# A change to a kernel

A Trainium2 kernel in Tile. Each change is traced through the code before it is run; then its result is given, and at the end why.

## The inputs

From the reference program:

~~~python
D_MODEL = 1024
BATCH = 1
SEQ = 256
DEPTH = 2
HEAD_DIM = 64
ROPE_DIM = HEAD_DIM // 4
ROPE_THETA = 500000.0
RMS_EPS = 1e-6
Q_BLOCK = 128
NEG_INF = -1e30
POS_BIG = 1e30
MOBA_HEADS = 6
MOBA_BLOCK = 256
MOBA_TOPK = 3
NSA_HEADS = 4
NSA_CMP_LEN = 32
NSA_CMP_STRIDE = 16
NSA_CMP_HIDDEN = 4 * HEAD_DIM
NSA_SLC_BLOCK = 64
NSA_SLC_TOPN = 16
NSA_WINDOW = 512
FOX_HEADS = 6
N_BRANCH = 3
MOBA_W = MOBA_HEADS * HEAD_DIM
NSA_W = NSA_HEADS * HEAD_DIM
FOX_W = FOX_HEADS * HEAD_DIM
IN_SPLITS = (MOBA_W,) * 4 + (NSA_W,) + (HEAD_DIM,) * 6 + (3 * NSA_HEADS, NSA_W) + (FOX_W,) * 3 + (FOX_HEADS, FOX_W, N_BRANCH * D_MODEL)
IN_COLS = sum(IN_SPLITS)
ATTN_SCALE = HEAD_DIM ** -0.5
kernel_name = "hybrid_moba_nsa_fox_gated"
_drawn_inputs = setup_inputs
def setup_inputs(seed: int = 0) -> dict:
    key = jax.random.key(seed)
    ks = jax.random.split(key, 16)
    f32 = jnp.float32
    def nrm(k, shape, scale):
        return jax.random.normal(k, shape, f32) * scale
    cmp_in = NSA_CMP_LEN * HEAD_DIM
    return {
        'x': nrm(ks[0], (BATCH, SEQ, D_MODEL), 1.0),
        'norm_g': 1.0 + nrm(ks[1], (DEPTH, D_MODEL), 0.02),
        'w_in': nrm(ks[2], (DEPTH, D_MODEL, IN_COLS), D_MODEL ** -0.5),
        'b_f': 3.0 + nrm(ks[3], (DEPTH, FOX_HEADS), 0.5),
        'b_gate': nrm(ks[4], (DEPTH, N_BRANCH * D_MODEL), 0.01),
        'moba_qk_g': 1.0 + nrm(ks[5], (DEPTH, 2, HEAD_DIM), 0.02),
        'nsa_q_g': 1.0 + nrm(ks[6], (DEPTH, HEAD_DIM), 0.02),
        'nsa_k_g': 1.0 + nrm(ks[7], (DEPTH, 3, HEAD_DIM), 0.02),
        'fox_qk_g': 1.0 + nrm(ks[8], (DEPTH, 2, HEAD_DIM), 0.02),
        'cmp_pe': nrm(ks[9], (DEPTH, 2, NSA_CMP_LEN, HEAD_DIM), 0.1),
        'cmp_w1': nrm(ks[10], (DEPTH, 2, cmp_in, NSA_CMP_HIDDEN), cmp_in ** -0.5),
        'cmp_w2': nrm(ks[11], (DEPTH, 2, NSA_CMP_HIDDEN, HEAD_DIM), NSA_CMP_HIDDEN ** -0.5),
        'w_up_moba': nrm(ks[12], (DEPTH, MOBA_W, D_MODEL), MOBA_W ** -0.5),
        'w_up_nsa': nrm(ks[13], (DEPTH, NSA_W, D_MODEL), NSA_W ** -0.5),
        'w_up_fox': nrm(ks[14], (DEPTH, FOX_W, D_MODEL), FOX_W ** -0.5),
        'w_out': nrm(ks[15], (DEPTH, D_MODEL, D_MODEL), D_MODEL ** -0.5),
    }
def setup_inputs(seed=0):
    import zlib
    import numpy as np
    out = dict(_drawn_inputs(seed))
    spreads = {}
    factors = {'norm_g': 6.865,
     'b_gate': 8.0,
     'moba_qk_g': 8.0,
     'nsa_q_g': 8.0,
     'nsa_k_g': 8.0,
     'fox_qk_g': 8.0,
     'cmp_pe': 4.179}
    for name, (base, spread) in spreads.items():
        noise = np.random.default_rng([zlib.crc32(name.encode()), seed]).standard_normal(out[name].shape)
        drawn = base * np.exp(spread * noise) if base else spread * noise
        out[name] = __import__('jax').numpy.asarray(drawn.astype(out[name].dtype))
    for name, factor in factors.items():
        out[name] = (out[name] * factor).astype(out[name].dtype)
    return out
~~~

## The kernel

This version passes the check below. Parts that the changes do not touch are left out, as marked.

~~~python
from contextlib import ExitStack
import numpy as np
import concourse.bass as bass
import concourse.tile as tile
from concourse import mybir
from concourse._compat import with_exitstack
F32 = mybir.dt.float32
F32R = mybir.dt.float32r
AF = mybir.ActivationFunctionType
ALU = mybir.AluOpType
AX = mybir.AxisListType
PSUM = bass.MemoryType.PSUM
S, D, L, HD = 256, 1024, 2, 64
KD = D // 128
NT = S // 128
# ... lines 16 to 18 left out
MH, NH, FH = 6, 4, 6
CL, CS, CH = 32, 16, 256
NCMP = (S - CL) // CS + 1
NEG = -1e30
BIG = 3e38
C_MQ, C_MK, C_MV, C_MZ = 0, 384, 768, 1152
C_NQ, C_KW = 1536, 2048
C_FQ, C_FK, C_FV, C_FF = 2444, 2828, 3212, 3596
C_GL = 3986
K_TRI, K_MASK, K_CMASK, K_CM01 = 0, 128, 384, 448
K_COS, K_SIN, K_CROPE, K_SEL, K_E = 512, 544, 576, 608, 640
# ... lines 30 to 54 left out
    for kv in range(2):
        for part in range(2):
# ... lines 57 to 60 left out
    return np.eye(128, dtype=np.float32), k
@with_exitstack
def trunk(ctx, tc, x, norm_g, w_in, b_f, b_gate, moba_qk_g, nsa_q_g, nsa_k_g, fox_qk_g,
# ... lines 64 to 69 stand in the diff
    wst = ctx.enter_context(tc.tile_pool(name="wst", bufs=2))
    wsp = ctx.enter_context(tc.tile_pool(name="wsp", bufs=6))
    wk = ctx.enter_context(tc.tile_pool(name="wk", bufs=2))
    sm = ctx.enter_context(tc.tile_pool(name="sm", bufs=2))
    pacc = ctx.enter_context(tc.tile_pool(name="pacc", bufs=4, space=PSUM))
# ... lines 75 to 93 left out
    zer = const.tile([128, 1], F32, name="zer")
# ... lines 95 to 101 left out
    def bcast(src, off, *dims):
        return bass.AP(tensor=src.tensor, offset=src.offset + off, ap=[list(d) for d in dims])
    def small_loads():
        nc.scalar.dma_start(tabs, tabs_d)
        for r0, src, n in ((0, moba_qk_g, 4), (4, nsa_q_g, 2), (6, nsa_k_g, 6), (12, fox_qk_g, 4)):
            nc.scalar.dma_start(grow[r0:r0 + n], bcast(src, 0, (HD, n), (0, 2), (1, HD)))
            nc.scalar.dma_start(gbc[:, r0:r0 + n, :], bcast(src, 0, (0, 128), (HD, n), (1, 16)))
        nc.scalar.dma_start(ncg, bcast(nsa_k_g, 0, (0, 16), (3 * HD, L), (1, HD)))
        nc.scalar.dma_start(bfb, bcast(b_f, 0, (0, 128), (FH, L), (1, FH)))
        nc.scalar.dma_start(per, cmp_pe.rearrange("l v i d -> i l v d"))
        nc.scalar.dma_start(w2s, cmp_w2.rearrange("l v (c p) d -> p l v c d", p=128))
# ... lines 113 to 116 left out
    def first_consts():
        pg = pat.tile([128, 512], F32, name="at")
        T.transpose(pg[:, 0:16], rows, ident[0:16, 0:16])
        V.tensor_copy(ngc, pg[:, 0:16])
    def late_consts():
        V.memset(ones1, 1.0)
        G.memset(zer, 0.0)
        pg = pat.tile([128, 512], F32, name="at")
# ... lines 125 to 133 left out
        G.tensor_copy(cpos, zer.to_broadcast([128, S]))
        G.tensor_copy(cneg, zer.to_broadcast([128, S]))
    nosync = mybir.DependencyInfo(mybir.DependencyClass.NoSync, mybir.DependencyReason.DATA)
# ... lines 137 to 183 stand in the diff
            if len(shape) == 3:
                return a.rearrange("p (a b) -> p a b", a=shape[1])[:, :, 0:shape[2]]
            return a[:, 0:shape[1]]
        v, y, a = tile_("rs_v"), tile_("rs_y"), tile_("rs_a")
        V.tensor_scalar(v, src, mul, EPS, op0=ALU.mult, op1=ALU.add)
        after(A.activation(y, v, AF.Ln), pre)
        A.activation(y, y, AF.Exp, scale=-0.5)
        V.scalar_tensor_tensor(a, v, -0.5, y, op0=ALU.mult, op1=ALU.mult)
        V.tensor_tensor(a, a, y, op=ALU.mult)
        V.scalar_tensor_tensor(dst, a, 1.5, y, op0=ALU.add, op1=ALU.mult)
    def new_T():
        return [(pgs.tile([128, KD, 128], F32R, name="hT", tag="page"),
                 pgs.tile([128, KD, 128], F32R, name="lT", tag="page")) for _ in range(NT)]
    def transpose_split(dst, k0, blocks, gains=None):
        n = len(blocks)
        h, lo = dst[0][:, k0:k0 + n, :], dst[1][:, k0:k0 + n, :]
        ps = pat.tile([128, 512], F32, name="at")
        p3 = ps[:, 0:n * 128].rearrange("p (k c) -> p k c", k=n)
        for k in range(n):
            T.transpose(p3[:, k, :], blocks[k], ident)
        if gains is not None:
            f = wk.tile([128, 4, 128], F32, name="spl")[:, 0:n]
            V.tensor_tensor(f, p3, gains[:, :, None].to_broadcast([128, n, 128]), op=ALU.mult)
            p3 = f
        A.activation(h, p3, AF.Copy)
# ... lines 209 to 237 stand in the diff
                g = gbc[:, gain_row(key, l), :]
                rt = lay.tile([128, NT, 2, 16], F32, name="rtab_" + key)
                cv = tabs[:, K_COS:K_COS + 32].rearrange("p (t c) -> p t c", t=NT)
                sv = tabs[:, K_SIN:K_SIN + 32].rearrange("p (t c) -> p t c", t=NT)
                G.tensor_tensor(rt[:, :, 0, :], cv, g[:, None, 0:16].to_broadcast([128, NT, 16]), op=ALU.mult)
                G.tensor_tensor(rt[:, :, 1, 0:8], sv[:, :, 0:8],
                                g[:, None, 8:16].to_broadcast([128, NT, 8]), op=ALU.mult)
                G.tensor_tensor(rt[:, :, 1, 8:16], sv[:, :, 8:16],
                                g[:, None, 0:8].to_broadcast([128, NT, 8]), op=ALU.mult)
                sh["rtab"][key] = rt
        def evac(ps, t, col, n, dst):
            A.activation(dst, ps[t][:, col:col + n], AF.Copy, scale=sh["r"][:, t:t + 1])
        def sumsq(ss, ps, t, col, nh, h0=0):
            sq = wk.tile([128, 384], F32, name="sq")[:, 0:nh * HD]
            A.activation(sq, ps[t][:, col:col + nh * HD], AF.Square, scale=sh["r"][:, t:t + 1])
            V.tensor_reduce(ss[:, t, h0:h0 + nh], sq.rearrange("p (h d) -> p h d", d=HD), axis=AX.X, op=ALU.add)
        def head_factors(ss, nh):
            rr = sm.tile([128, NT, 8], F32, name="rr")[:, :, 0:nh]
            rsqrt(rr, ss[:, :, 0:nh], 1.0 / HD, (128, NT, nh))
            V.tensor_tensor(rr, rr, sh["r"][:, :, None].to_broadcast([128, NT, nh]), op=ALU.mult)
            return rr
# ... lines 259 to 268 left out
        def to_cols(q, dst, t, pairs, key):
            ps = pat.tile([128, 512], F32, name="at")
            p3 = ps[:, 0:pairs * 128].rearrange("p (k c) -> p k c", k=pairs)
            qf = q.rearrange("p h d -> p (h d)")
            for k in range(pairs):
# ... lines 274 to 312 stand in the diff
            p = wk.tile([128, 384], F32, name="p")
            pt = wk.tile([128, 384], F32, name="pt")
            for t in range(NT):
                nk = 128 * (t + 1)
                sp = ps[:, t * 128:t * 128 + nk]
                qs = slice(t * 128, (t + 1) * 128)
                T.matmul(sp, qT[lo:lo + HD, h // 2, qs], kTf(lo)[:, 0:nk], start=True, stop=not bias)
                if bias:
                    r = slice(lo, lo + 38)
                    T.matmul(sp, selr[r, h:h + 1].to_broadcast([38, 128]), cneg[r, 0:nk], start=False, stop=False)
                    T.matmul(sp, cpos[r, qs], selr[r, h:h + 1].to_broadcast([38, nk]), start=False, stop=True)
                u = wk.tile([128, 256], F32, name="u")[:, 0:nk]
                nm = sm.tile([128, 1], F32, name="nm", bufs=4)
                V.tensor_tensor_reduce(out=u, in0=sp, in1=tabs[:, K_MASK + 256 - nk:K_MASK + 256],
# ... lines 327 to 356 stand in the diff
            for t in range(NT):
                o = sh["om"][t][:, 384:640].rearrange("p (h d) -> p h d", d=HD)
                g = rsum[:, t, :, None].to_broadcast([128, NH, HD])
                if first:
                    V.tensor_tensor(o, bank[:, t], g, op=ALU.mult)
                else:
                    tmp = wk.tile([128, 512], F32, name="tmp", bufs=3)
# ... lines 364 to 378 stand in the diff
            sh["kT2"] = lay.tile([128, 2, S], F32, name="kT2")
            sh["kv"] = lay.tile([128, NT, 128], F32, name="kv")
            sh["vsl"] = lay.tile([128, NT, HD], F32, name="vsl")
            ss = new_ss()
            for t in range(NT):
                evac(ps, t, 256, 128, sh["kv"][:, t, :])
                sumsq(ss, ps, t, 0, 4)
# ... lines 386 to 393 stand in the diff
            sh["ng"] = lay.tile([128, NT, 12], F32, name="ng")
            ss = new_ss()
            for t in range(NT):
                sumsq(ss, ps, t, 0, 1)
# ... lines 398 to 414 stand in the diff
            for v in range(2):
                zf = wk.tile([128, 16, 16], F32, name="zf", bufs=1)
                V.tensor_tensor(zf, ps[:, 0:S].rearrange("p (a b) -> p a b", b=16),
                                peT[:, l, v * 16:v * 16 + 16][:, None, :].to_broadcast([128, 16, 16]), op=ALU.add)
                for kv in range(2):
                    r = slice(kv * 64, kv * 64 + 64)
                    zh = Z[v][r, :, 2 * kv, :].rearrange("p o b -> p b o")
# ... lines 422 to 452 stand in the diff
                         tabs[0:63, K_SEL:K_SEL + 30], start=True, stop=True)
            hid = ps[:, 0:64].rearrange("p (c j) -> p c j", c=2)[:, :, 0:30]
            sg = sm.tile([128, 2, 30], F32, name="sg")
            hs = sm.tile([128, 2, 30], F32, name="hs")
            A.activation(sg, hid, AF.Exp, scale=-1.0)
# ... lines 458 to 463 stand in the diff
                    T.matmul(ps[0:NCMP, kv * HD:(kv + 1) * HD], hs[:, c, kv * NCMP:(kv + 1) * NCMP],
                             w2s[:, l, kv, c, :], start=c == 0, stop=c == 1)
            kc = sm.tile([16, 2, HD], F32, name="kc")[0:NCMP]
            vc = sm.tile([16, HD], F32, name="vc")[0:NCMP]
# ... lines 468 to 479 left out
            G.tensor_tensor(rb[:, :, 0:8], kc[:, :, 8:16], cr[:, None, 16:24].to_broadcast([NCMP, 2, 8]), op=ALU.mult)
            G.tensor_tensor(rb[:, :, 8:16], kc[:, :, 0:8], cr[:, None, 24:32].to_broadcast([NCMP, 2, 8]), op=ALU.mult)
            G.tensor_tensor(kc[:, :, 0:16], ra, rb, op=ALU.add)
            kcb = lay.tile([128, 2, 32], F32, name="kcb")
# ... lines 484 to 495 stand in the diff
            wc = lay.tile([128, NT, 4], F32, name="wc")
            for t in range(NT):
                ps = pat.tile([128, 512], F32, name="at")
# ... lines 499 to 502 left out
                uc = wk.tile([128, 4, 32], F32, name="uc")
# ... lines 504 to 506 left out
                V.tensor_tensor(uc, s3, cm[:, None, :].to_broadcast([128, 4, 32]), op=ALU.add)
                V.tensor_reduce(mc, uc, axis=AX.X, op=ALU.max)
                V.tensor_tensor(uc, uc, mc[:, :, None].to_broadcast([128, 4, 32]), op=ALU.subtract)
# ... lines 510 to 519 stand in the diff
        def fz_post():
            ps = sh["ps_fz"]
            xf = sm.tile([128, NT, FH], F32, name="xf")
# ... lines 523 to 538 left out
            V.tensor_scalar(y, d, 2.0 / 17, 2.0 / 15, op0=ALU.mult, op1=ALU.add)
            for m in (13, 11, 9, 7, 5, 3, 1):
                V.tensor_tensor(y, y, d, op=ALU.mult)
# ... lines 542 to 547 stand in the diff
            T.matmul(ps[0:FH, 128:256], y[:, 1, :], tri, start=False, stop=True)
            cs = sm.tile([FH, S], F32, name="cs", bufs=1)
            A.activation(cs, ps[0:FH, 0:S], AF.Copy, scale=1.0 / SCALE)
            V.tensor_copy(cpos[0:FH], cs)
            hi = cpos[0:FH].bitcast(F32)
            for r in (0, 64):
                if r:
                    A.activation(cpos[r:r + FH], hi, AF.Copy)
                V.tensor_tensor(cpos[r + 32:r + 32 + FH], cs, hi, op=ALU.subtract)
# ... lines 557 to 688 stand in the diff
    import concourse.bacc as bacc
    from concourse.bass_utils import run_bass_kernel_spmd
# ... lines 691 to 696 left out
    args = [nc.dram_tensor(n, a.shape, mybir.dt.from_np(a.dtype), kind="ExternalInput").ap()
            for n, a in arrays.items()]
    args.append(nc.dram_tensor("out_0_dram", (1, S, D), F32, kind="ExternalOutput").ap())
# ... lines 700 to 703 left out
~~~

## The check

Each version is built for the chip and then run in the instruction-level simulator with its race detector on. The run must end, and the outputs must be finite and agree with the reference within bounds. A version can fail by a data race, a semaphore race, a deadlock, NaN or inf, wrong values, a read of memory that it has not written, or a refusal by the build. The simulator fills memory that was never written with NaN and refuses most reads of bytes that still belong to an earlier tile. Tile gives a tile its slot at its first write; tiles of one tag take their slots in the order in which the code first writes them, while other ready work may be reordered; a deadlock over slots is found when the kernel is built.

## Change 1, to the kernel above

~~~diff
--- before.py
+++ after.py
@@ -64,6 +64,8 @@
           cmp_pe, cmp_w1, cmp_w2, w_up_moba, w_up_nsa, w_up_fox, w_out, ident_d, tabs_d, out):
     nc = tc.nc
     V, A, G, T = nc.vector, nc.scalar, nc.gpsimd, nc.tensor
+    HEADS, LAG_S, LAG_P = 2, 3.0, 1.2
+    ctx.enter_context(tc.manual_schedule(engines={mybir.EngineType.PE}))
     const = ctx.enter_context(tc.tile_pool(name="const", bufs=1))
     lay = ctx.enter_context(tc.tile_pool(name="lay", bufs=1))
     pgs = ctx.enter_context(tc.tile_pool(name="pgs", bufs=18))
@@ -137,47 +139,94 @@
     def after(i, others):
         for o in others:
             tc.add_manual_dep(i.ins, o.ins.name, nosync, reason="one table set after the other")
-    def stream(loads, n):
-        parts = []
-        per_tile = 1024 // n
-        for block in loads:
-            st = wst.tile([128, 2048], F32, name="st")
+    clock = [0.0]
+    running, waiting = [], []
+    def unit(gen, deps=(), lag=1.5, limit=None):
+        u = {"gen": gen, "deps": list(deps), "lag": lag, "limit": limit, "at": 0.0, "done": None}
+        waiting.append(u)
+        return u
+    def advance(u):
+        try:
+            u["at"] = clock[0] + next(u["gen"])
+        except StopIteration:
+            u["done"] = clock[0]
+            running.remove(u)
+    def tick(us):
+        clock[0] += us
+        for u in list(running):
+            if u["at"] <= clock[0]:
+                advance(u)
+        for u in list(waiting):
+            if any(d["done"] is None or d["done"] + u["lag"] > clock[0] for d in u["deps"]):
+                continue
+            if u["limit"] and sum(r["limit"] is not None for r in running) >= u["limit"]:
+                continue
+            waiting.remove(u)
+            running.append(u)
+            advance(u)
+    def finish(*us):
+        while any(u["done"] is None for u in us):
+            tick(0.25)
+    AHEAD = 6
+    tiles = []
+    used = [0, 0]
+    def chunk(blocks, n):
+        out_ = []
+        for block in blocks:
             kk = max(b for _, b, _ in block)
-            v = st[:, 0:kk * n].rearrange("p (k n) -> p k n", n=n)
-            for a, b, src in block:
+            st = {"block": block, "n": n, "kk": kk}
+            m = 1024 // n
+            for k in range(0, kk, m):
+                w_ = {"st": st, "k": k, "m": min(m, kk - k)}
+                tiles.append(w_)
+                out_ += [(w_, i) for i in range(w_["m"])]
+        return out_
+    def split(w_):
+        st = w_["st"]
+        n, kk = st["n"], st["kk"]
+        if "t" not in st:
+            st["t"] = wst.tile([128, 2048], F32, name="st")
+            v = st["t"][:, 0:kk * n].rearrange("p (k n) -> p k n", n=n)
+            for a, b, src in st["block"]:
                 if isinstance(src, tuple):
                     for r, s_ in src:
                         nc.sync.dma_start(v[r, a:b], s_)
                 else:
                     nc.sync.dma_start(v[:, a:b], src)
-            for k in range(0, kk, per_tile):
-                m = min(per_tile, kk - k)
-                sv = st[:, k * n:(k + m) * n]
-                wh = wsp.tile([128, 1024], F32R, name="wh")
-                wl = wsp.tile([128, 1024], F32R, name="wl")
-                h, lo = wh[:, 0:m * n], wl[:, 0:m * n]
-                A.activation(h, sv, AF.Copy)
-                V.tensor_tensor(lo, sv, h.bitcast(F32), op=ALU.subtract)
-                for i in range(m):
-                    parts.append((h[:, i * n:(i + 1) * n], lo[:, i * n:(i + 1) * n]))
-        return parts
+        c = w_["m"] * n
+        sv = st["t"][:, w_["k"] * n:w_["k"] * n + c]
+        wh = wsp.tile([128, 1024], F32R, name="wh")
+        wl = wsp.tile([128, 1024], F32R, name="wl")
+        w_["h"], w_["l"] = wh[:, 0:c], wl[:, 0:c]
+        A.activation(w_["h"], sv, AF.Copy)
+        V.tensor_tensor(w_["l"], sv, w_["h"].bitcast(F32), op=ALU.subtract)
+    def part(p):
+        w_, i = p
+        at = tiles.index(w_, used[0])
+        used[0] = at
+        while used[1] < min(at + AHEAD, len(tiles)):
+            split(tiles[used[1]])
+            used[1] += 1
+        n = w_["st"]["n"]
+        return w_["h"][:, i * n:(i + 1) * n], w_["l"][:, i * n:(i + 1) * n]
     def rows_of(w, k0, k1, c0, n):
         return w[k0 * 128:k1 * 128, c0:c0 + n].rearrange("(k p) n -> p k n", p=128)
-    def stream_cols(w, c0, n):
-        return lambda: stream([[(0, 4, rows_of(w, 0, 4, c0, n))], [(0, 4, rows_of(w, 4, 8, c0, n))]], n)
+    def cols(w, c0, n):
+        return chunk([[(0, 4, rows_of(w, 0, 4, c0, n))], [(0, 4, rows_of(w, 4, 8, c0, n))]], n)
     def mm3(ps, sh, sl, wh, wl, first, last):
         T.matmul(ps, sh, wh, start=first, stop=False)
         T.matmul(ps, sh, wl, start=False, stop=False)
         T.matmul(ps, sl, wh, start=False, stop=last)
     def new_acc():
         return [pacc.tile([128, 512], F32, name="acc") for _ in range(NT)]
-    def dense(ps, act, parts, n, k0=0, t_outer=False):
-        last = len(parts) - 1
-        order = [(i, t) for t in range(NT) for i in range(last + 1)] if t_outer else \
-            [(i, t) for i in range(last + 1) for t in range(NT)]
-        for i, t in order:
-            h, lo = parts[i]
-            mm3(ps[t][:, 0:n], act[t][0][:, k0 + i, :], act[t][1][:, k0 + i, :], h, lo, i == 0, i == last)
+    def dense(ps, act, parts, n, ks=None, order=None):
+        ks = list(ks if ks is not None else range(len(parts)))
+        for i, t in order or [(i, t) for i in range(len(parts)) for t in range(NT)]:
+            h, lo = part(parts[i])
+            k = ks[i]
+            mm3(ps[t][:, 0:n], act[t][0][:, k, :], act[t][1][:, k, :], h, lo, i == 0, i == len(parts) - 1)
+            if order or t == NT - 1:
+                tick(3 * n * 0.00042 * (1 if order else NT))
     def rsqrt(dst, src, mul, shape, pre=()):
         def tile_(nm):
             a = sm.tile([128, 16], F32, name=nm)[0:shape[0]]
@@ -209,29 +258,29 @@
         V.tensor_tensor(lo, p3, h.bitcast(F32), op=ALU.subtract)
     def blocks_of(a, k0, n):
         return [a[:, k * 128:(k + 1) * 128] for k in range(k0, k0 + n)]
-    steps = []
-    state = {"sigs": [], "pre": None}
+    state = {"sigs": []}
     def layer(l):
         w = w_in[l]
         sh = {}
         exps, sigs = [], []
-        def add(load, mm, soon=(), then=()):
-            steps.append((load, list(soon), list(then), mm))
+        def begin():
+            sh["pre"] = A.preload_act_table_set("natural_log_exp_and_others")
+            after(sh["pre"], state["sigs"])
+            sh["om"] = [pgs.tile([128, D], F32, name=f"om{i}", tag="page") for i in range(NT)]
+            sh["ssq"] = sm.tile([128, NT], F32, name="ssq")
+            sh["hT"] = new_T()
+            sh["z"] = [pgs.tile([128, D], F32, name=f"z{t}", tag="page") for t in range(NT)]
         def start(t):
-            if t == 0:
-                sh["pre"] = A.preload_act_table_set("natural_log_exp_and_others")
-                after(sh["pre"], state["sigs"])
-                sh["om"] = [pgs.tile([128, D], F32, name=f"om{i}", tag="page") for i in range(NT)]
-                sh["ssq"] = sm.tile([128, NT], F32, name="ssq")
-                sh["hT"] = new_T()
+            if l:
+                yield 1.2
             for g in range(2):
                 transpose_split(sh["hT"][t], g * 4, blocks_of(xs[t], g * 4, 4),
                                 ngc[:, l * KD + g * 4:l * KD + g * 4 + 4])
+                yield 0.1
             A.activation(sh["om"][t], xs[t], AF.Square, accum_out=sh["ssq"][:, t:t + 1])
         def start_r():
             sh["r"] = lay.tile([128, NT], F32, name="rt")
             rsqrt(sh["r"], sh["ssq"], 1.0 / D, (128, NT), [sh["pre"]])
-            sh["z"] = [pgs.tile([128, D], F32, name=f"z{t}", tag="page") for t in range(NT)]
         def rope_tables():
             sh["rtab"] = {}
             for key in ("nq", "ns", "nw", "mq", "mk"):
@@ -274,39 +323,44 @@
                 T.transpose(p3[:, k, :], qf[:, k * 128:(k + 1) * 128], ident)
             gr = gain_row(key, l)
             A.activation(dst[:, :, t * 128:(t + 1) * 128], p3, AF.Copy, scale=gcol[:, gr:gr + 1])
-        def heads_to_cols(ps, rr, col, nh, key, dst):
-            for t in range(NT):
-                q = wk.tile([128, 6, HD], F32, name="qn")[:, 0:nh]
+        def heads_scaled(ps, rr, col, nh, key):
+            res = []
+            for t in range(NT):
+                q = wk.tile([128, 6, HD], F32, name="qn", bufs=4)[:, 0:nh]
+                res.append(q)
                 V.tensor_tensor(q, ps[t][:, col:col + nh * HD].rearrange("p (h d) -> p h d", d=HD),
                                 rr[:, t, 0:nh][:, :, None].to_broadcast([128, nh, HD]), op=ALU.mult)
                 if key in sh["rtab"]:
                     rope(q, key, t, nh)
-                to_cols(q, dst[:, 0:nh // 2], t, nh // 2, key)
-        def shared_key(ps, col, rr, i, key, which):
-            for t in range(NT):
-                q = wk.tile([128, 6, HD], F32, name="qn")[:, 0:2]
+            return res
+        def shared_scaled(ps, col, rr, i, key):
+            res = []
+            for t in range(NT):
+                q = wk.tile([128, 6, HD], F32, name="qn", bufs=4)[:, 0:2]
+                res.append(q)
                 V.tensor_scalar(q, ps[t][:, col:col + HD][:, None, :].to_broadcast([128, 2, HD]),
                                 rr[:, t, i:i + 1], None, op0=ALU.mult)
                 rope(q, key, t, 2)
-                to_cols(q, sh["kT2"][:, which:which + 1], t, 1, key)
+            return res
         def new_ss():
             return sm.tile([128, NT, 8], F32, name="ss")
         def qk_post(key):
-            def run():
-                ps = sh["ps_" + key]
-                sh["T_" + key] = pgs.tile([128, 3, S], F32, name="qkT", tag="page")
-                ss = new_ss()
-                for t in range(NT):
-                    sumsq(ss, ps, t, 0, 6)
-                heads_to_cols(ps, head_factors(ss, 6), 0, 6, key, sh["T_" + key])
-            return run
+            ps = sh["ps_" + key]
+            sh["T_" + key] = pgs.tile([128, 3, S], F32, name="qkT", tag="page")
+            ss = new_ss()
+            for t in range(NT):
+                sumsq(ss, ps, t, 0, 6)
+            qs = heads_scaled(ps, head_factors(ss, 6), 0, 6, key)
+            yield 6.0
+            for t in range(NT):
+                to_cols(qs[t], sh["T_" + key], t, 3, key)
+                yield 0.2
         def v_post(key):
-            def run():
-                ps = sh["ps_" + key]
-                sh[key] = pgs.tile([128, NT, 384], F32, name="v", tag="page")
-                for t in range(NT):
-                    evac(ps, t, 0, 384, sh[key][:, t, :])
-            return run
+            ps = sh["ps_" + key]
+            sh[key] = pgs.tile([128, NT, 384], F32, name="v", tag="page")
+            for t in range(NT):
+                evac(ps, t, 0, 384, sh[key][:, t, :])
+            yield 0
         def attend(qT, kTf, vf, h, bank, hb, rsum, bias=False):
             lo = (h % 2) * HD
             ps = pat.tile([128, 512], F32, name="at")
@@ -327,30 +381,40 @@
                                        scale=-SCALE, scalar=BIG, op0=ALU.add, op1=ALU.min, accum_out=nm)
                 exps.append(A.activation(p[:, t * 128:t * 128 + nk], u, AF.Exp, bias=nm, scale=-1.0,
                                          accum_out=rsum[:, t, hb:hb + 1]))
+            yield LAG_S
             pts = pat.tile([128, 512], F32, name="at")
             for s in range(3):
                 T.transpose(pts[:, s * 128:(s + 1) * 128], p[:, s * 128:(s + 1) * 128], ident)
             V.tensor_copy(pt, pts[:, 0:384])
+            yield LAG_P
             T.matmul(bank[:, 0, hb, :], pt[:, 0:128], vf(0), start=True, stop=True)
             T.matmul(bank[:, 1, hb, :], pt[:, 128:256], vf(0), start=True, stop=False)
             T.matmul(bank[:, 1, hb, :], pt[:, 256:384], vf(1), start=False, stop=True)
         def new_bank(nh):
             b = po.tile([128, 512], F32, name="o")
             return b[:, 0:NT * nh * HD].rearrange("p (t h d) -> p t h d", t=NT, h=nh)
-        def heads3(q, k, v, g, zc, bias):
-            def run():
-                bank = new_bank(3)
-                rsum = sm.tile([128, NT, 4], F32, name="rsum")[:, :, 0:3]
-                kT, vv = sh["T_" + k], sh[v]
-                for h3 in range(3):
-                    h = g * 3 + h3
-                    attend(sh["T_" + q], lambda lo: kT[lo:lo + HD, h // 2, :],
-                           lambda kt: vv[:, kt, h * HD:(h + 1) * HD], h, bank, h3, rsum, bias)
+        def group(nh, head, close, deps):
+            g = {}
+            def run(i):
+                if i == 0:
+                    g["bank"] = new_bank(nh)
+                    g["rsum"] = sm.tile([128, NT, 4], F32, name="rsum")[:, :, 0:nh]
+                yield from head(i, g["bank"], g["rsum"])
+                g["n"] = g.get("n", 0) + 1
+                if g["n"] == nh:
+                    close(g["bank"], g["rsum"])
+            return [unit(run(i), deps, 1.5, HEADS) for i in range(nh)]
+        def heads3(q, k, v, g, zc, bias, deps):
+            def head(h3, bank, rsum):
+                h = g * 3 + h3
+                return attend(sh["T_" + q], lambda lo: sh["T_" + k][lo:lo + HD, h // 2, :],
+                              lambda kt: sh[v][:, kt, h * HD:(h + 1) * HD], h, bank, h3, rsum, bias)
+            def close(bank, rsum):
                 V.reciprocal(rsum, rsum)
                 for t in range(NT):
                     V.tensor_tensor(sh["om"][t][:, zc + g * 192:zc + g * 192 + 192].rearrange("p (h d) -> p h d", d=HD),
                                     bank[:, t], rsum[:, t, :, None].to_broadcast([128, 3, HD]), op=ALU.mult)
-            return run
+            return group(3, head, close, deps)
         def gated(bank, rsum, b, first=False):
             V.reciprocal(rsum, rsum)
             V.tensor_tensor(rsum, rsum, sh["ng"].rearrange("p t (h b) -> p t h b", b=3)[:, :, :, b], op=ALU.mult)
@@ -364,15 +428,11 @@
                     o1 = tmp[:, 0:256].rearrange("p (h d) -> p h d", d=HD)
                     V.tensor_tensor(o1, bank[:, t], g, op=ALU.mult)
                     G.tensor_tensor(o, o, o1, op=ALU.add)
-        def nsa_heads(b, v):
-            def run():
-                bank = new_bank(4)
-                rsum = sm.tile([128, NT, 4], F32, name="rsum")
-                for h in range(NH):
-                    attend(sh["nqT"], lambda lo: sh["kT2"][lo:lo + HD, b, :], lambda kt: sh[v][:, kt, :],
-                           h, bank, h, rsum)
-                gated(bank, rsum, b + 1, b == 0)
-            return run
+        def nsa_heads(b, v, deps):
+            def head(h, bank, rsum):
+                return attend(sh["nqT"], lambda lo: sh["kT2"][lo:lo + HD, b, :], lambda kt: sh[v][:, kt, :],
+                              h, bank, h, rsum)
+            return group(4, head, lambda bank, rsum: gated(bank, rsum, b + 1, b == 0), deps)
         def post_a():
             ps = sh["ps_a"]
             sh["nqT"] = lay.tile([128, 2, S], F32, name="nqT")
@@ -386,8 +446,15 @@
                 sumsq(ss, ps, t, 384, 1, h0=4)
                 evac(ps, t, 448, HD, sh["vsl"][:, t, :])
             rr = head_factors(ss, 5)
-            heads_to_cols(ps, rr, 0, 4, "nq", sh["nqT"])
-            shared_key(ps, 384, rr, 4, "ns", 0)
+            qs = heads_scaled(ps, rr, 0, 4, "nq")
+            ks = shared_scaled(ps, 384, rr, 4, "ns")
+            yield 7.0
+            for t in range(NT):
+                to_cols(qs[t], sh["nqT"], t, 2, "nq")
+                yield 0.2
+            for t in range(NT):
+                to_cols(ks[t], sh["kT2"][:, 0:1], t, 1, "ns")
+                yield 0.2
         def post_b():
             ps = sh["ps_b"]
             sh["vw"] = lay.tile([128, NT, HD], F32, name="vw")
@@ -398,17 +465,18 @@
                 evac(ps, t, 64, HD, sh["vw"][:, t, :])
                 evac(ps, t, 128, 12, sh["ng"][:, t, :])
                 evac(ps, t, 140, 256, sh["z"][t][:, 384:640])
-            shared_key(ps, 0, head_factors(ss, 1), 0, "nw", 1)
+            ks = shared_scaled(ps, 0, head_factors(ss, 1), 0, "nw")
             ng = sh["ng"]
             A.activation(ng, ng, AF.Exp, scale=-1.0)
             V.tensor_scalar(ng, ng, 1.0, None, op0=ALU.add)
             V.reciprocal(ng, ng)
+            yield 5.0
+            for t in range(NT):
+                to_cols(ks[t], sh["kT2"][:, 1:2], t, 1, "nw")
+                yield 0.2
         def cmp_tokens():
-            Z = [pgs.tile([128, 16, 4, 16], F32R, name=f"Z{v}", tag="page") for v in range(2)]
-            for v in range(2):
-                for r, k in ((slice(0, 64), 2), (slice(64, 128), 0)):
-                    G.tensor_copy(Z[v][r, :, k:k + 2, :],
-                                  zer[r][:, :, None, None].to_broadcast([64, 16, 2, 16]))
+            Z = sh["Z"]
+            yield 0
             ps = pat.tile([128, 512], F32, name="at")
             for t in range(NT):
                 T.transpose(ps[:, t * 128:(t + 1) * 128], sh["kv"][:, t, :], ident)
@@ -422,31 +490,34 @@
                     zl = Z[v][r, :, 2 * kv + 1, :].rearrange("p o b -> p b o")
                     A.activation(zh, zf[r], AF.Copy)
                     V.tensor_tensor(zl, zf[r], zh.bitcast(F32), op=ALU.subtract)
-            sh["Z"] = Z
-        def load_w1(c):
-            def run():
-                blocks = []
-                for i in (2 * c, 2 * c + 1):
-                    src = tuple((slice(kv * 64, kv * 64 + 64),
-                                 cmp_w1[l, kv, i * 8 * HD:(i + 1) * 8 * HD, :].rearrange("(i d) n -> d i n", d=HD))
-                                for kv in range(2))
-                    blocks.append([(0, 8, src)])
-                return stream(blocks, CH)
-            return run
-        def mm_w1(c):
-            def run(parts):
-                if c == 0:
-                    sh["U"] = pacc.tile([128, 512], F32, name="acc")
-                U = sh["U"][0:63, 0:CH]
-                for j, (h, lo) in enumerate(parts):
-                    i = c * 16 + j
-                    st = sh["Z"][c][:, j].rearrange("p k b -> p (k b)")[:, c:c + 63]
-                    T.matmul(U, st, h, start=i == 0, stop=False)
-                    T.matmul(U, st, lo, start=False, stop=i == CL - 1)
-            return run
+        def cmp_zeros():
+            sh["Z"] = [pgs.tile([128, 16, 4, 16], F32R, name=f"Z{v}", tag="page") for v in range(2)]
+            for z_ in sh["Z"]:
+                for r, k in ((slice(0, 64), 2), (slice(64, 128), 0)):
+                    G.tensor_copy(z_[r, :, k:k + 2, :], zer[r][:, :, None, None].to_broadcast([64, 16, 2, 16]))
+        def load_w1():
+            blocks = []
+            for i in range(4):
+                src = tuple((slice(kv * 64, kv * 64 + 64),
+                             cmp_w1[l, kv, i * 8 * HD:(i + 1) * 8 * HD, :].rearrange("(i d) n -> d i n", d=HD))
+                            for kv in range(2))
+                blocks.append([(0, 8, src)])
+            return chunk(blocks, CH)
+        def mm_w1(parts):
+            sh["U"] = pacc.tile([128, 512], F32, name="acc")
+            U = sh["U"][0:63, 0:CH]
+            for i in range(CL):
+                h, lo = part(parts[i])
+                c, j = divmod(i, 16)
+                st = sh["Z"][c][:, j].rearrange("p k b -> p (k b)")[:, c:c + 63]
+                T.matmul(U, st, h, start=i == 0, stop=False)
+                T.matmul(U, st, lo, start=False, stop=i == CL - 1)
+                if i % 4 == 3:
+                    tick(8 * 0.125)
         def cmp_post():
             Us = wk.tile([64, CH], F32, name="zf", bufs=1)
             A.activation(Us[0:63], sh["U"][0:63, 0:CH], AF.Copy)
+            yield 1.0
             ps = pat.tile([128, 512], F32, name="at")
             for c in range(2):
                 T.matmul(ps[:, c * 32:c * 32 + 30], Us[0:63, c * 128:(c + 1) * 128],
@@ -458,6 +529,7 @@
             V.tensor_scalar(sg, sg, 1.0, None, op0=ALU.add)
             V.reciprocal(sg, sg)
             V.tensor_tensor(hs, hid, sg, op=ALU.mult)
+            yield 3.0
             ps = pat.tile([128, 512], F32, name="at")
             for kv in range(2):
                 for c in range(2):
@@ -484,12 +556,13 @@
             vcb = lay.tile([128, 4, HD], F32, name="vcb")
             G.memset(kcb, 0.0)
             G.memset(vcb, 0.0)
+            for h in range(4):
+                A.activation(vcb[32 * h:32 * h + NCMP, h, :], vc, AF.Copy)
+            yield 6.0
             ps = pat.tile([128, 512], F32, name="at")
             T.transpose(ps[:, 0:NCMP], kc.rearrange("p a d -> p (a d)"), ident[0:NCMP, 0:NCMP])
             for a in range(2):
                 V.tensor_copy(kcb[a * 64:a * 64 + 64, a, 0:NCMP], ps[a * 64:a * 64 + 64, 0:NCMP])
-            for h in range(4):
-                A.activation(vcb[32 * h:32 * h + NCMP, h, :], vc, AF.Copy)
             sh["kcb"], sh["vcb"] = kcb, vcb
         def cmp_heads():
             bank = new_bank(4)
@@ -510,10 +583,12 @@
                 exps.append(A.activation(uc, uc, AF.Exp, scale=SCALE))
                 V.tensor_reduce(wc[:, t, :], uc, axis=AX.X, op=ALU.add)
                 V.tensor_tensor(uc, uc, c1[:, None, :].to_broadcast([128, 4, 32]), op=ALU.mult)
+                yield 3.0
                 pt = pat.tile([128, 512], F32, name="at")
                 T.transpose(pt[:, 0:128], uc.rearrange("p h j -> p (h j)"), ident)
                 pc = wk.tile([128, 128], F32, name="pc")
                 V.tensor_copy(pc, pt[:, 0:128])
+                yield LAG_P
                 T.matmul(bank[:, t].rearrange("p h d -> p (h d)"), pc, sh["vcb"].rearrange("p h d -> p (h d)"),
                          start=True, stop=True)
             gated(bank, wc, 0)
@@ -542,6 +617,7 @@
                 V.tensor_scalar(y, y, 2.0 / m, None, op0=ALU.add)
             V.tensor_tensor(y, y, e, op=ALU.mult)
             V.tensor_tensor(y, mn, y, op=ALU.subtract)
+            yield 8.0
             ps = pat.tile([128, 512], F32, name="at")
             T.matmul(ps[0:FH, 0:128], y[:, 0, :], tri, start=True, stop=True)
             T.matmul(ps[0:FH, 128:256], y[:, 0, :], ones1, start=True, stop=False)
@@ -557,132 +633,191 @@
                 A.activation(cneg[r:r + FH], hi, AF.Copy, scale=-1.0)
                 V.tensor_tensor(cneg[r + 32:r + 32 + FH], hi, cs, op=ALU.subtract)
         def load_gl(c):
-            ld = stream_cols(w, C_GL + c * 512, 512)
-            def run():
-                bg = wk.tile([128, 512], F32, name="tmp", bufs=3)
-                nc.sync.dma_start(bg, bcast(b_gate, l * 3 * D + c * 512, (0, 128), (1, 512)))
-                sh["bg", c] = bg
-                return ld()
-            return run
-        def mm_gl(c):
-            def run(parts):
+            return cols(w, C_GL + c * 512, 512)
+        def mm_gl(c, parts):
+            bg = wk.tile([128, 512], F32, name="tmp", bufs=3)
+            nc.sync.dma_start(bg, bcast(b_gate, l * 3 * D + c * 512, (0, 128), (1, 512)))
+            ps = new_acc()
+            dense(ps, sh["hT"], parts, 512)
+            b, n = divmod(c, 2)
+            if c == 0:
+                sh["gl"] = [[None] * 3 for _ in range(NT)]
+            for t in range(NT):
+                if n == 0:
+                    sh["gl"][t][b] = pgs.tile([128, D], F32, name=f"gl{t}", tag="page")
+                V.scalar_tensor_tensor(sh["gl"][t][b][:, n * 512:(n + 1) * 512], ps[t],
+                                       sh["r"][:, t:t + 1], bg, op0=ALU.mult, op1=ALU.add)
+        def gate_out(c):
+            if c == 0:
+                sh["oT"] = new_T()
+            for t in range(NT):
+                s_ = wk.tile([128, 512], F32, name="tmp", bufs=3)
+                zc = sh["z"][t][:, c * 512:(c + 1) * 512]
+                oc = sh["om"][t][:, c * 512:(c + 1) * 512]
+                i = A.activation(s_, zc, AF.Sigmoid)
+                after(i, exps)
+                sigs.append(i)
+                G.tensor_tensor(zc, zc, s_, op=ALU.mult)
+                V.tensor_tensor(oc, oc, zc, op=ALU.mult)
+            yield 5.0
+            for t in range(NT):
+                transpose_split(sh["oT"][t], c * 4, blocks_of(sh["om"][t], c * 4, 4))
+                yield 0.2
+        def gate_sig(b):
+            for t in range(NT):
+                i = A.activation(sh["gl"][t][b], sh["gl"][t][b], AF.Sigmoid)
+                after(i, exps)
+                sigs.append(i)
+            yield 0
+        def load_up(n):
+            c = n * 512
+            return chunk([
+                [(0, 3, rows_of(w_up_moba[l], 0, 3, c, 512)), (3, 4, rows_of(w_up_nsa[l], 0, 1, c, 512))],
+                [(0, 1, rows_of(w_up_nsa[l], 1, 2, c, 512)), (1, 4, rows_of(w_up_fox[l], 0, 3, c, 512))]], 512)
+        def mm_up(n, parts):
+            if n == 0:
+                sh["mg"] = [pgs.tile([128, D], F32, name=f"mg{t}", tag="page") for t in range(NT)]
+                sh["mT"] = new_T()
+            for b, (k0, k1) in enumerate(((0, 3), (3, 5), (5, 8))):
                 ps = new_acc()
-                dense(ps, sh["hT"], parts, 512)
-                b, n = divmod(c, 2)
-                if c == 0:
-                    sh["gl"] = [[None] * 3 for _ in range(NT)]
+                dense(ps, sh["oT"], parts[k0:k1], 512, range(k0, k1))
                 for t in range(NT):
-                    if n == 0:
-                        sh["gl"][t][b] = pgs.tile([128, D], F32, name=f"gl{t}", tag="page")
-                    V.scalar_tensor_tensor(sh["gl"][t][b][:, n * 512:(n + 1) * 512], ps[t],
-                                           sh["r"][:, t:t + 1], sh["bg", c], op0=ALU.mult, op1=ALU.add)
-            return run
-        def gate_out(c):
-            def run():
-                if c == 0:
-                    sh["oT"] = new_T()
+                    g = sh["gl"][t][b][:, n * 512:(n + 1) * 512]
+                    m = sh["mg"][t][:, n * 512:(n + 1) * 512]
+                    if b == 0:
+                        V.tensor_tensor(m, ps[t], g, op=ALU.mult)
+                    else:
+                        tmp = wk.tile([128, 512], F32, name="tmp", bufs=3)
+                        V.tensor_tensor(tmp, ps[t], g, op=ALU.mult)
+                        (G if b == 1 else V).tensor_tensor(m, m, tmp, op=ALU.add)
+        def merged_T(n):
+            yield 3.0
+            for t in range(NT):
+                transpose_split(sh["mT"][t], n * 4, blocks_of(sh["mg"][t], n * 4, 4))
+                yield 0.2
+        def load_out():
+            wo = w_out[l]
+            return [chunk([[(0, 4, rows_of(wo, 4 * kh, 4 * kh + 4, n * 512, 512))]], 512)
+                    for kh in range(2) for n in range(2)]
+        def mm_out(parts, between):
+            acc = [new_acc() for _ in range(2)]
+            def steps(kh, n, t):
+                for i in range(4):
+                    h, lo = part(parts[kh * 2 + n][i])
+                    k = kh * 4 + i
+                    mm3(acc[n][t], sh["mT"][t][0][:, k, :], sh["mT"][t][1][:, k, :], h, lo, k == 0, k == KD - 1)
+                    tick(3 * 0.215)
+            for n in range(2):
                 for t in range(NT):
-                    s_ = wk.tile([128, 512], F32, name="tmp", bufs=3)
-                    zc = sh["z"][t][:, c * 512:(c + 1) * 512]
-                    oc = sh["om"][t][:, c * 512:(c + 1) * 512]
-                    i = A.activation(s_, zc, AF.Sigmoid)
-                    after(i, exps)
-                    sigs.append(i)
-                    G.tensor_tensor(zc, zc, s_, op=ALU.mult)
-                    V.tensor_tensor(oc, oc, zc, op=ALU.mult)
-                    transpose_split(sh["oT"][t], c * 4, blocks_of(sh["om"][t], c * 4, 4))
-            return run
-        def gate_sig(b):
-            def run():
-                for t in range(NT):
-                    i = A.activation(sh["gl"][t][b], sh["gl"][t][b], AF.Sigmoid)
-                    after(i, exps)
-                    sigs.append(i)
-            return run
-        def load_up(n):
-            def run():
-                c = n * 512
-                return stream([
-                    [(0, 3, rows_of(w_up_moba[l], 0, 3, c, 512)), (3, 4, rows_of(w_up_nsa[l], 0, 1, c, 512))],
-                    [(0, 1, rows_of(w_up_nsa[l], 1, 2, c, 512)), (1, 4, rows_of(w_up_fox[l], 0, 3, c, 512))]], 512)
-            return run
-        def mm_up(n):
-            def run(parts):
-                if n == 0:
-                    sh["mg"] = [pgs.tile([128, D], F32, name=f"mg{t}", tag="page") for t in range(NT)]
-                    sh["mT"] = new_T()
-                for b, (k0, k1) in enumerate(((0, 3), (3, 5), (5, 8))):
-                    ps = new_acc()
-                    dense(ps, sh["oT"], parts[k0:k1], 512, k0)
-                    for t in range(NT):
-                        g = sh["gl"][t][b][:, n * 512:(n + 1) * 512]
-                        m = sh["mg"][t][:, n * 512:(n + 1) * 512]
-                        if b == 0:
-                            V.tensor_tensor(m, ps[t], g, op=ALU.mult)
-                        else:
-                            tmp = wk.tile([128, 512], F32, name="tmp", bufs=3)
-                            V.tensor_tensor(tmp, ps[t], g, op=ALU.mult)
-                            (G if b == 1 else V).tensor_tensor(m, m, tmp, op=ALU.add)
-                for t in range(NT):
-                    transpose_split(sh["mT"][t], n * 4, blocks_of(sh["mg"][t], n * 4, 4))
-            return run
-        def mm_out(n):
-            def run(parts):
-                ps = new_acc()
-                dense(ps, sh["mT"], parts, 512, t_outer=n == 1)
-                for t in range(NT):
+                    steps(0, n, t)
+            for t in range(NT):
+                for n in range(2):
+                    steps(1, n, t)
                     xn = xs[t][:, n * 512:(n + 1) * 512]
-                    V.tensor_tensor(xn, xn, ps[t], op=ALU.add)
+                    V.tensor_tensor(xn, xn, acc[n][t], op=ALU.add)
                     if l == L - 1:
                         nc.sync.dma_start(out[0, t * 128:(t + 1) * 128, n * 512:(n + 1) * 512], xn)
-                if n == 1:
-                    state["sigs"] = sigs
-            return run
-        def proj(name, c0, n, soon=(), then=()):
-            def mm(parts):
-                sh["ps_" + name] = new_acc()
-                dense(sh["ps_" + name], sh["hT"], parts, n)
-            add(stream_cols(w, c0, n), mm, soon, then)
+                between(t)
+        def proj(name, c0, n):
+            parts = cols(w, c0, n)
+            def mm(starts=None):
+                ps = sh["ps_" + name] = new_acc()
+                if starts is None:
+                    dense(ps, sh["hT"], parts, n)
+                else:
+                    for t in range(NT):
+                        finish(starts[t])
+                        dense(ps, sh["hT"], parts, n, order=[(i, t) for i in range(KD)])
+            return mm
         def z_post():
             for t in range(NT):
                 evac(sh["ps_mz"], t, 0, 384, sh["z"][t][:, 0:384])
-        first = [lambda: start(0), lambda: start(1), start_r]
-        if l == 0:
-            first = [first_consts] + first + [small_loads, late_consts]
-        first.append(rope_tables)
-        proj("a", C_NQ, 512, first)
-        proj("mv", C_MV, 384, [post_a])
-        proj("b", C_KW, 396, [v_post("mv")])
-        add(load_w1(0), mm_w1(0), [cmp_tokens, post_b])
-        add(load_w1(1), mm_w1(1))
-        proj("mq", C_MQ, 384, [], [nsa_heads(0, "vsl")])
-        proj("mz", C_MZ, 384, [qk_post("mq"), cmp_post], [cmp_heads])
-        proj("mk", C_MK, 384, [z_post], [nsa_heads(1, "vw")])
-        proj("fv", C_FV, 384, [qk_post("mk")])
-        proj("fq", C_FQ, 384, [v_post("fv")], [heads3("mq", "mk", "mv", 0, 0, False)])
-        proj("fz", C_FF, 390, [qk_post("fq")], [heads3("mq", "mk", "mv", 1, 0, False)])
-        proj("fk", C_FK, 384, [fz_post])
-        add(load_gl(0), mm_gl(0), [qk_post("fk")])
-        add(load_gl(1), mm_gl(1), [], [heads3("fq", "fk", "fv", 0, 640, True)])
-        add(load_gl(2), mm_gl(2), [], [heads3("fq", "fk", "fv", 1, 640, True)])
-        add(load_gl(3), mm_gl(3))
-        add(load_gl(4), mm_gl(4), [], [gate_out(0), gate_sig(0)])
-        add(load_gl(5), mm_gl(5), [], [gate_out(1), gate_sig(1)])
-        add(load_up(0), mm_up(0), [], [gate_sig(2)])
-        add(load_up(1), mm_up(1))
-        add(stream_cols(w_out[l], 0, 512), mm_out(0))
-        add(stream_cols(w_out[l], 512, 512), mm_out(1))
+            yield 0
+        mm = {}
+        def queue_loads():
+            for name, c0, n in (("a", C_NQ, 512), ("mv", C_MV, 384), ("b", C_KW, 396)):
+                mm[name] = proj(name, c0, n)
+            sh["w1"] = load_w1()
+            for name, c0, n in (("mq", C_MQ, 384), ("mz", C_MZ, 384), ("mk", C_MK, 384),
+                                ("fv", C_FV, 384), ("fq", C_FQ, 384), ("fz", C_FF, 390), ("fk", C_FK, 384)):
+                mm[name] = proj(name, c0, n)
+            sh["gls"] = [load_gl(c) for c in range(6)]
+            sh["ups"] = [load_up(n) for n in range(2)]
+            sh["outs"] = load_out()
+        def run(starts, following):
+            mm["a"](starts)
+            start_r()
+            if l == 0:
+                small_loads()
+                late_consts()
+            rope_tables()
+            cmp_zeros()
+            ua = unit(post_a())
+            mm["mv"]()
+            uv = unit(v_post("mv"))
+            uz = unit(cmp_tokens(), [ua])
+            mm["b"]()
+            ub = unit(post_b())
+            finish(uz)
+            mm_w1(sh["w1"])
+            uc = unit(cmp_post())
+            hs = nsa_heads(0, "vsl", [ua])
+            mm["mq"]()
+            uq = unit(qk_post("mq"))
+            h2 = nsa_heads(1, "vw", [ua, ub] + hs)
+            mm["mz"]()
+            unit(z_post())
+            hc = unit(cmp_heads(), [uc, ua] + hs, 1.5, HEADS)
+            mm["mk"]()
+            uk = unit(qk_post("mk"))
+            hm = heads3("mq", "mk", "mv", 0, 0, False, [uq, uk, uv])
+            hm += heads3("mq", "mk", "mv", 1, 0, False, [uq, uk, uv])
+            mm["fv"]()
+            uv = unit(v_post("fv"))
+            mm["fq"]()
+            uq = unit(qk_post("fq"))
+            mm["fz"]()
+            uf = unit(fz_post())
+            mm["fk"]()
+            uk = unit(qk_post("fk"))
+            hf = heads3("fq", "fk", "fv", 0, 640, True, [uq, uk, uv, uf])
+            hf += heads3("fq", "fk", "fv", 1, 640, True, [uq, uk, uv, uf])
+            every = hs + h2 + [hc] + hm + hf
+            for c in range(4):
+                mm_gl(c, sh["gls"][c])
+            finish(*every)
+            g0, g1 = unit(gate_out(0)), unit(gate_out(1))
+            unit(gate_sig(0))
+            mm_gl(4, sh["gls"][4])
+            unit(gate_sig(1))
+            mm_gl(5, sh["gls"][5])
+            unit(gate_sig(2))
+            finish(g0, g1)
+            mm_up(0, sh["ups"][0])
+            m0 = unit(merged_T(0))
+            mm_up(1, sh["ups"][1])
+            m1 = unit(merged_T(1))
+            finish(m0)
+            state["sigs"] = sigs
+            mm_out(sh["outs"], following)
+            finish(m1)
+        return {"queue": queue_loads, "begin": begin, "start": start, "run": run}
+    layers = [layer(l) for l in range(L)]
+    for ly in layers:
+        ly["queue"]()
+    first_consts()
+    starts = []
+    def start(ly, t):
+        if t == 0:
+            ly["begin"]()
+        starts.append(unit(ly["start"](t)))
+    for t in range(NT):
+        start(layers[0], t)
     for l in range(L):
-        layer(l)
-    parts = steps[0][0]()
-    for i, (_, soon, then, mm) in enumerate(steps):
-        for f in soon:
-            f()
-        nxt = steps[i + 1][0]() if i + 1 < len(steps) else None
-        for f in then:
-            f()
-        mm(parts)
-        parts = nxt
+        now = list(starts)
+        starts.clear()
+        nxt = layers[l + 1] if l + 1 < L else None
+        layers[l]["run"](now, lambda t: nxt and start(nxt, t))
 _INS = ['x', 'norm_g', 'w_in', 'b_f', 'b_gate', 'moba_qk_g', 'nsa_q_g', 'nsa_k_g', 'fox_qk_g',
         'cmp_pe', 'cmp_w1', 'cmp_w2', 'w_up_moba', 'w_up_nsa', 'w_up_fox', 'w_out']
 def kernel(**inputs):
~~~

### Trace

1. The diff, hunk by hunk.
- Head of `trunk`: `HEADS, LAG_S, LAG_P`, and `tc.manual_schedule` for PE.
- `stream` is replaced by a trace-time clock (`unit`, `tick`, `finish`), a global `tiles` list with `used`, and `chunk`, `split`, `part`; tags `st` (2), `wh`/`wl` (6 each). `dense` takes `ks` and `order`.
- `begin` and `start` become separate; `om`, `hT`, `z` are named in `begin`.
- `heads_scaled` and `shared_scaled`: tag `qn` goes to 4 buffers. The posts become generators.
- `attend`, `group`, `heads3`, `nsa_heads`, `cmp_heads`: yields between scores, transposes and value products; tags `p`, `pt`, `u`, `rsum`, PSUM `at` and `o`.
- `cmp_zeros`, `load_w1`, `mm_w1`, `cmp_post`, `fz_post`: `Z` is zeroed earlier, and yields are added.
- `mm_gl`, `gate_out`, `gate_sig`, `mm_up`, `merged_T`, `mm_out`: `bg` is loaded inside `mm_gl`; `mm_out` holds four accumulators.
- Driver: all weights of both layers are queued, then `run` is called per layer.

2. Pages (18 slots), counted in traced order. After `mm_w1` the live set is `hT` 4, `om` 2, `z` 2 and `mv` 1. Adding `T_mq`, `T_mk`, `fv`, `T_fq` and `T_fk` gives at most 14. `mm_gl(0)` to `mm_gl(3)` add four `gl` pages, making at most 18. By `finish(*every)` the six q/k/v pages are retired, leaving 12; `oT` adds 4 and `gl` for b = 2 adds 2, again at most 18. In `mm_up` the set is `gl` 6, `oT` 4, `mg` 2, `mT` 4 = 16. The count never passes 18.

3. Accumulators (`bufs=4`). Each projection holds two. Its post is started by the first `tick` of the next projection, and it reads the bank before its first `yield`. So two old and two new are live. `mm_out` holds exactly four, released by `V.tensor_tensor(xn, xn, acc[n][t], op=ALU.add)`. The count fits.

4. `qn` with four slots: `post_a` takes 2 + 2 before `yield 7.0`. With 8 ticks of about 0.97 us in `mv`, it starts at 0.97 and resumes at the first tick of `b`. It ends by the fifth tick there. `post_b` begins only in `mm_w1`, so its two tiles find free slots.

5. Are the gates written before `mm_up` reads them? `gate_sig(2)` is queued after `mm_gl(5)`, and its body runs at the first `tick` inside `mm_up(0)`. That is before the b = 2 read, which follows three `dense` calls. For `mT` blocks 4 to 7, `m1` starts at the first of the 16 ticks of `steps(0, ...)` and finishes around the seventh. `steps(1, ...)` reads them after tick 16. Traced order puts the writes first.

6. The heads: `p` is live over `LAG_S`, and `limit` 2 bounds it at two tiles. `hs` closes through `gated`, which needs `sh["ng"]`; `post_b` writes it at the first tick of `mm_w1`, before `hs` is created. The buffer counts of `pat` and `po` stand in lines left out, so no sum is made of them.

7. Now the weight lookup:
`at = tiles.index(w_, used[0])`
`used[0] = at`
The search begins at the tile last used, so it finds a tile only at that index or a later one. Does every caller walk the tiles forward?

8. For the ordinary `dense` order, `[(i, t) for i in range(len(parts)) for t in range(NT)]`, i only rises and both t share a part. For `mv`, n = 384 and m = 1024 // 384 = 2. Blocks of four parts give two tiles each, and indices rise 4, 4, 5, 5 and so on per part. `mm_w1` also rises, over four parts a tile. These walk forward.

9. The first projection does not. `proj("a", C_NQ, 512)` makes two blocks of 4 parts with m = 1024 // 512 = 2, so four tiles, indices 0 to 3. They are the first in `tiles`, since `layers[0]["queue"]()` runs first. `mm["a"](starts)` gets the list of two units, which is not `None`, and so runs:
`for t in range(NT): finish(starts[t]); dense(..., order=[(i, t) for i in range(KD)])`.
Trip t = 0: i = 0, 1 give `at` 0; i = 2, 3 give 1; i = 4, 5 give 2; i = 6, 7 give 3. At the end `used[0]` is 3 and `used[1]` is min(3 + 6, len) = 9.
Trip t = 1, i = 0: `part(parts[0])` carries tile 0 and calls `tiles.index(tile0, 3)`. Tile 0 stands at index 0, before the start of the search.

10. Could an equal dict at index 3 or later save it? `list.index` compares by identity, then by equality. Unsplit tiles (index 9 and up) have the keys `st`, `k`, `m` only, while tile 0 also has `h` and `l`, so their lengths differ. Tile 3 has `k` = 2 against tile 0's `k` = 0; tiles 5 and 7, the second halves of their blocks, differ from it likewise. Tiles 4, 6 and 8 agree in `k` and `m`, but `st["n"]` is 384 there against 512. None is equal unless dict comparison itself fails, so Python raises ValueError while the kernel is being traced.

11. Does a catch or reset close this? `used` is written only in `part`, and only `split` progress goes into `used[1]`. `advance` catches `StopIteration` alone, around `next`. `dense` here is called straight from `run`, outside any generator. Nothing intercepts the error.

12. The same fault stands a second time in `mm_out`: `steps(0, 0, 0)` walks the two tiles of `parts[0]`, then `steps(0, 0, 1)` asks for the first of them again with `used[0]` already on the second. Its `kh = 1` loop, which runs t outside n, goes back as well. These places are not reached.

13. Residency would not have been the trouble at step 9. On the second trip tiles 0 to 8 have been split, and tile 0's `wh` would have to stay live while nine are requested from six slots. With an order kept by PE, that would be a slot deadlock at build. It ranks second, because the exception comes while the instructions are still being recorded.

14. Weighing: steps 2 to 6 show orders and counts that hold as far as printed. Step 9 is certain on every schedule, since it is plain Python executed in the first projection of layer 0. No program comes out of tracing. The forecast is that the build stops with an error from `tiles.index`, which falls under a refusal by the build; the deadlock of step 13 is the next candidate if the lookup were somehow to succeed.

Verdict before the run: the build refuses it (chance of passing: 6 in 100).

### Result

The version was refused by the build.

~~~text
ValueError: {'st': {'block': [(0, 4, AP(tensor=DRamTensorHandle(name='in_w_in_dram', shape=VecI64([2, 1024, 7058]), dtype=dt.float32, base_partition=0, manual_sbuf_range=None, manual_base_name=None, donated_from=None), offset=1536, ap=[[7058, 128], [903424, 4], [1, 512]], const_val=None, runtime_checks=(), dep_tracking_offset=None))], 'n': 512, 'kk': 4, 't': AP(tensor=Tile(name='st_163', shape=VecI64([128, 2048]), dtype=dt.float32, base_partition=0, manual_sbuf_range=None, manual_base_name=None, donated_from=None), offset=0, ap=[[2048, 128], [1, 2048]], const_val=None, runtime_checks=(), dep_tracking_offset=None)}, 'k': 0, 'm': 2, 'h': AP(tensor=Tile(name='wh_165', shape=VecI64([128, 1024]), dtype=dt.float32r, base_partition=0, manual_sbuf_range=None, manual_base_name=None, donated_from=None), offset=0, ap=[[1024, 128], [1, 1024]], const_val=None, runtime_checks=(), dep_tracking_offset=N
  line 748, in run: mm["a"](starts)
  line 730, in mm: dense(ps, sh["hT"], parts, n, order=[(i, t) for i in range(KD)])
  line 225, in dense: h, lo = part(parts[i])
  line 205, in part: at = tiles.index(w_, used[0])
~~~

## Trying a fix

Step 9 found it: the printed dict has 'n': 512, 'kk': 4, 'k': 0, offset=1536, so it is tile 0 of `proj("a")`, sought from index 3. The message is cut inside 'h'. Storing each position also cures the second place, in `mm_out`, named by step 12.

~~~diff
--- before.py
+++ after.py
@@ -178,5 +178,5 @@
             m = 1024 // n
             for k in range(0, kk, m):
-                w_ = {"st": st, "k": k, "m": min(m, kk - k)}
+                w_ = {"st": st, "k": k, "m": min(m, kk - k), "at": len(tiles)}
                 tiles.append(w_)
                 out_ += [(w_, i) for i in range(w_["m"])]
@@ -203,5 +203,5 @@
     def part(p):
         w_, i = p
-        at = tiles.index(w_, used[0])
+        at = w_["at"]
         used[0] = at
         while used[1] < min(at + AHEAD, len(tiles)):
~~~

A stored position makes going back legal, and `used[1]` never falls, so no tile is split twice. The risk is step 13: nine tiles are requested with six slots. PE needs only tiles 0 to 3 until its second trip frees tile 0, so tile 6 should merely wait; `mm_out` revisits four tiles at most. Left-out PSUM counts, the SBUF total and slot orders under fixed PE order weigh more. Chance of passing: 77 in 100.

The patched version passed the check.

The run confirms that stored positions mend the lookup, and that nine tiles requested of six slots do not stop this build; the patched version was not run on a chip. No hunk was tested alone. The patch cures the fault and gives up nothing of the change: look-ahead, the t-outer order and PE's fixed order stay. `used[0] = at` still stands but nothing reads it. `mm_out`, the other place, is covered by the same edit.

## Why change 1 failed

The rule is Python's: `tiles.index(w_, used[0])` looks only at index `used[0]` and later, so a caller that asks again for a part of an earlier tile gets a ValueError, unless an equal dict stands at that index or later; step 10 shows that none does here.

The kernel before the change also had a t-outer pass (`t_outer=n == 1`). It was safe there because `stream` returned a list and `dense` indexed it with `h, lo = parts[i]`.

On a chip. The build refuses this version, so no program exists and nothing reaches a chip.

The trace in hindsight. Step 9 decided it.

Step 10 is false in "`st["n"]` is 384 there" for tile 8. Tiles 4 to 7 are `mv`; tile 8 is the first of `b`, with n = 396. It is still unequal to tile 0.

Step 13 is false in "would be a slot deadlock at build". The patched version keeps `AHEAD = 6`, six slots and the t-outer order, so it makes the same nine requests and passes. Tiles 6 to 8 only wait: the t = 1 matmuls need tiles 0 to 3, which are resident, and none of the later ones. Step 14 repeats this as "the next candidate".

Step 12's second place is real. The patched version keeps that loop, harmless without the search.

To carry over. When a weight stream gains a cursor that only moves forward, run every caller's loop order against it, above all those with t outside the parts, which ask for the first part again after the cursor has moved to a later tile.
